# A change to a kernel

A Trainium2 kernel in raw Bass. Each change is traced through the code before it is run; then its result is given, and at the end why.

## The inputs

From the reference program:

~~~python
D_MODEL = 1024
BATCH = 1
SEQ = 256
DEPTH = 1
HEAD_DIM = 64
RMS_EPS = 1e-6
NEG_INF = -1e30
ATTN_SCALE = HEAD_DIM ** -0.5
POOL_WIDTH = 512
POOL_GROUPS = 4
POOL_GROUP_DIM = POOL_WIDTH // POOL_GROUPS
POOL_WINDOWS = (2, 4, 8, 16)
SWA_Q_HEADS = 8
SWA_KV_HEADS = 2
SWA_GROUP = SWA_Q_HEADS // SWA_KV_HEADS
SWA_WINDOW = 128
SWA_BLOCK = 128
SWA_WIDTH = SWA_Q_HEADS * HEAD_DIM
SWA_KV_WIDTH = SWA_KV_HEADS * HEAD_DIM
MOBA_HEADS = 8
MOBA_BLOCK = 256
MOBA_TOPK = 3
MOBA_Q_CHUNK = 64
MOBA_WIDTH = MOBA_HEADS * HEAD_DIM
N_BRANCH = 3
IN_SIZES = (POOL_WIDTH, POOL_WIDTH,
            SWA_WIDTH, SWA_KV_WIDTH, SWA_KV_WIDTH, SWA_WIDTH,
            MOBA_WIDTH, MOBA_WIDTH, MOBA_WIDTH, MOBA_WIDTH,
            N_BRANCH * D_MODEL)
IN_WIDTH = sum(IN_SIZES)
DEPTH_2 = 2
CHUNK = 64
LEFT_CHUNKS = 8
BAND_CHUNKS = LEFT_CHUNKS + 1
BAND = BAND_CHUNKS * CHUNK
MIX_WIDTH = D_MODEL
RWKV_WIDTH = MIX_WIDTH // 2
ATT_WIDTH = MIX_WIDTH - RWKV_WIDTH
DECAY_LORA = 64
def setup_inputs(seed=0):
    out = dict(first_inputs(seed))
    for name, value in second_inputs(seed + 1).items():
        if name != "x":
            out[name + "_2"] = value
    return out
def setup_inputs(seed=0):
    import zlib
    import numpy as np
    out = dict(_drawn_inputs(seed))
    spreads = {}
    factors = {'sink_logits': 8.0,
     'l0_a0_2': 3.565,
     'l0_k_k_2': 4.249,
     'l0_lnx_b_2': 6.618,
     'l1_pw1_b_2': 6.966,
     'l1_dw_b_2': 3.564,
     'l1_ln_b_2': 7.48,
     'l1_pw2_b_2': 4.721}
    for name, (base, spread) in spreads.items():
        noise = np.random.default_rng([zlib.crc32(name.encode()), seed]).standard_normal(out[name].shape)
        drawn = base * np.exp(spread * noise) if base else spread * noise
        out[name] = __import__('jax').numpy.asarray(drawn.astype(out[name].dtype))
    for name, factor in factors.items():
        out[name] = (out[name] * factor).astype(out[name].dtype)
    return out
~~~

## The kernel

This version passes the check below. Parts that the changes do not touch are left out, as marked.

~~~python
from contextlib import ExitStack
import math
import numpy as np
import concourse.bass as bass
from concourse import mybir
F32 = mybir.dt.float32
F32R = mybir.dt.float32r
ALU = mybir.AluOpType
ACT = mybir.ActivationFunctionType
AX_X = mybir.AxisListType.X
P = 128
T = 256
NT = T // P
DM = 1024
KC = DM // P
# ... lines 16 to 67 left out
VECS = [("norm_g", 8), ("pool_scale", 4), ("l0_norm_mix_2", 8), ("l0_shift_mu_2", 14),
        ("l0_w0_2", 4), ("l0_a0_2", 4), ("l0_k_k_2", 4), ("l0_k_a_2", 4), ("l0_r_k_2", 4),
        ("l0_lnx_w_2", 4), ("l0_lnx_b_2", 4), ("l0_norm_ffn_2", 8), ("l1_norm_mix_2", 8),
        ("l1_pw1_b_2", 16), ("l1_dw_b_2", 8), ("l1_ln_w_2", 8), ("l1_ln_b_2", 8),
# ... lines 72 to 80 left out
OUT_PIECES = ((0, 0, DM), (1, 0, DM // 2), (1, DM // 2, DM))
# ... lines 82 to 86 left out
    def use(self, name, bank=None):
# ... lines 88 to 97 left out
def plan():
# ... lines 99 to 107 left out
        for b, bank in enumerate(banks):
# ... lines 109 to 113 left out
    def heads(first, n):
        for a in range(first, first + n + 2, 2):
            if a > first:
                s.use(f"pt{a - 2}", 4), s.use(f"pt{a - 1}", 5)
            if a < first + n:
                s.use(f"sc{a}", 2), s.use(f"sc{a + 1}", 3)
            if a > first:
# ... lines 121 to 137 left out
    for m, w in enumerate(("w_proj_a", "w_proj_b", "w_proj_c")):
        t_units(f"g{m}_", "w_in", GATES + m * DM, 4)
# ... lines 140 to 206 left out
    for i in range(4):
        s.unit("T", "l1_pw1_2", 0, 256 * i, s.use(f"pa{i}"))
        s.unit("T", "l1_pw1_2", 0, DM + 256 * i, s.use(f"pb{i}"))
        s.use(f"taps{i}", 4 + i)
    s.use("taps3b", 4)
    s.use("lnc"), s.use("lnm"), s.use("lnv")
# ... lines 213 to 218 left out
GAIN = {"n0": "norm_g", "n2": "l0_norm_mix_2", "f0": "l0_norm_ffn_2", "n4": "l1_norm_mix_2",
        "f1": "l1_norm_ffn_2"}
def build(nc, A, consts_d, ext_d, out_d):
# ... lines 222 to 233 left out
    with ctx:
# ... lines 235 to 237 left out
        def E(name):
            if name not in sems:
                sems[name] = ctx.enter_context(nc.semaphore(name))
            return sems[name]
# ... lines 242 to 248 left out
        xn = sb("xn", [P, NT, DM])
# ... lines 250 to 262 left out
        NSLOT = 13
        arena = sb("arena", [P, NSLOT * 1024])
# ... lines 265 to 271 left out
        def slot(n, count=1):
            return arena[:, n * 1024:(n + count) * 1024]
        def oslot(n, count=1):
            return over[:, n * 1024:(n + count) * 1024]
        def chunks(ap):
            return ap.rearrange("p (c t) -> p c t", t=T)
        def tiles(ap):
            return ap.rearrange("p (s n) -> p s n", s=NT)
        def vcol(name, i=0):
            return vt[:, VROW[name] + i:VROW[name] + i + 1]
# ... lines 282 to 292 left out
        ax, pooled = tiles(slot(0)), chunks(slot(1))
        sz = [chunks(slot(2 + m)) for m in range(3)]
        bq, cq, ck = chunks(slot(5)), chunks(slot(6)), chunks(slot(7))
        cv = tiles(slot(8))
        bk = chunks(arena[:, 9216:9216 + 512])
        bv = tiles(arena[:, 9216 + 512:9216 + 768])
        bvt = arena[:, 9216 + 768:9216 + 1024]
        poolw = arena[:, 10240:10240 + 512].rearrange("p (g d) -> p g d", g=4)
        pool_m = arena[:, 10752:10752 + 1536]
        late = pool_m[:, 1024:1536]
        gate = chunks(slot(11, 2))
        merged = chunks(slot(0, 2))
        vrows = arena[:, 6 * 1024:6 * 1024 + P]
        dwrows = arena[:, 6 * 1024 + P:6 * 1024 + 3 * P]
# ... lines 307 to 312 left out
        band = arena[:, 4096:6144].rearrange("p (h m) -> p h m", h=8)
        extr = arena[0:8, 4 * 1024:4 * 1024 + 384]
        rT, kT, vT = chunks(slot(0)), chunks(slot(1)), chunks(slot(2))
        xwa, xg = arena[:, 3072:3072 + T], arena[:, 3072 + T:3072 + 2 * T]
        q2, k2, v2 = chunks(slot(7)), chunks(slot(8)), tiles(slot(12))
        keep = slot(9)
        lora = arena[:, 10240:10240 + 1536].rearrange("p (m n) -> p m n", m=3)
        def spare(low, c):
            return yover[:, (12 * low + c) * T:(12 * low + c + 4) * T]
        LD, aT, gT = (ap.rearrange("p c t -> p (c t)") for ap in (ytmp[:, :, :], extra_t[:, :, :], chunks(slot(6))))
# ... lines 323 to 325 left out
        bHat, kHat = rk, Lc
        Bn, Kn, Vn = tiles(slot(3)), tiles(slot(10)), tiles(slot(11))
        Z = oslot(0, 2).rearrange("p (w s h d) -> p w s h d", w=2, s=NT, h=8)
        An = Z[:, 0, :, :, :].rearrange("p s h d -> p s (h d)")
        tset = [[half for pair in places for half in (pair[:, 0:512], pair[:, 512:1024])]
                for places in ((slot(2), kHat, bHat), (slot(9), oslot(2), extra_t.rearrange("p i n -> p (i n)")))]
        WT = chunks(slot(2))
        def products(g):
            return slot((7, 9, 8, 12)[g])
        def S(c):
            place = extra_t if c < 4 else over[:, 2048:3072].rearrange("p (i n) -> p i n", i=2)
            return place[:, (c % 4) // 2, (c % 2) * 256:(c % 2) * 256 + 256]
        SA = tiles(slot(4))
        YT = chunks(LD)
        centred, ysq = chunks(spare(0, 8)), chunks(spare(1, 8))
        group_sd = thb[:, 1, 0:T]
        acc = chunks(slot(0, 2))
        upad = arena[:, 2048:2048 + 8 * UCOLS].rearrange("p (c t) -> p c t", t=UCOLS)
# ... lines 344 to 350 stand in the diff
            at = 5120 + (i % 3) * 8 * UCOLS
            return arena[:, at:at + 8 * UCOLS].rearrange("p (j q t) -> p j q t", j=2, q=4)
        def tap_blocks(i):
            return yover[:, (i % 2) * 2048:(i % 2) * 2048 + 2048].rearrange("p (g b m) -> p g b m", g=TAP_GROUPS, m=32)
        filled = [E(f"filled{b}") for b in range(8)]
        emptied = [E(f"emptied{b}") for b in range(8)]
        def bank(name):
            return banks[:, PL.uses[name][0], :]
        def wait_full(eng, name):
            b, n = PL.uses[name]
            eng.wait_ge(filled[b], n + 1)
        def wait_empty(eng, name):
            b, n = PL.uses[name]
            eng.wait_ge(emptied[b], n + 1)
        def full(name):
            return filled[PL.uses[name][0]]
        def empty(name):
            return emptied[PL.uses[name][0]]
# ... lines 369 to 387 left out
        def _(sp):
            sp.dma_start(cst[:, 0:P], consts_d[:, 0:P]).then_inc(E("ident_loaded"), 16)
            for s in range(NT):
                sp.dma_start(xn[:, s, :], A["x"][0, s * P:(s + 1) * P, :]).then_inc(E(f"x_loaded{s}"), 16)
# ... lines 392 to 401 left out
            for n, (s, a, b) in enumerate(OUT_PIECES):
                sp.wait_ge(E("out_ready"), n + 1)
                sp.dma_start(out_d[0, s * P:(s + 1) * P, a:b], xn[:, s, a:b]).then_inc(E("out_stored"), 16)
            sp.wait_ge(E("out_stored"), 16 * len(OUT_PIECES))
        @block.gpsimd
        def _(pool):
# ... lines 408 to 414 left out
            def rows_rstd():
                for t in range(NT):
# ... lines 417 to 439 left out
            pool.dma_start(gfin, bass.AP(tensor=A["final_norm_g"].tensor, offset=0, ap=[[0, P], [1, DM]]))\
# ... lines 441 to 468 left out
            for c in range(4):
                nc.gpsimd.tensor_scalar(chunks(bonus)[:, c, :], chunks(bonus)[:, c, :], vcol("l0_lnx_b_2", c), None,
                                        ALU.add).then_inc(E("bonus_shifted"), 1)
# ... lines 472 to 476 left out
            for c in range(4):
                nc.gpsimd.tensor_scalar(chunks(gT)[:, c, :], chunks(gT)[:, c, :], vcol("l0_lnx_w_2", c), None,
                                        ALU.mult).then_inc(E("gates_folded"), 1)
            rows_rstd()
            for c in range(8):
                nc.gpsimd.memset(upad[:, c, 0:PAD], 0.0).then_inc(E("pad_zeroed"), 1)
                nc.gpsimd.memset(upad[:, c, PAD + T:UCOLS], 0.0).then_inc(E("pad_zeroed"), 1)
            for i in range(4):
                if i == 1:
                    pool.dma_start(pw2b, bass.AP(tensor=A["l1_pw2_b_2"].tensor, offset=0, ap=[[0, P], [1, DM]]))\
                        .then_inc(E("pw2b_loaded"), 16)
                pool.wait_ge(E("glu"), i + 1)
                if i >= 3:
                    wait_full(pool, f"taps{i - 3}")
                for q in range(4):
                    for r in range(SHIFTS):
                        pool.dma_start(shifted(i)[32 * r:32 * r + 32, :, q, 0:UCOLS - SHIFTS],
                                       upad[32 * q:32 * q + 32, 2 * i:2 * i + 2, r:r + UCOLS - SHIFTS])\
# ... lines 495 to 509 stand in the diff
            rows_rstd()
        @block.scalar
        def _(act):
            chain = [0]
            unit = [0]
            ysplit = [0]
            def mark(ins):
                chain[0] += 1
                ins.then_inc(E("act_steps"), 1)
            def sync():
                act.wait_ge(E("act_steps"), chain[0])
            def split(u):
                if u >= NU:
                    return
                act.wait_ge(E(f"unit_loaded{u % RAWS}"), 16 * (u // RAWS + 1))
                if u >= WBUFS:
                    wait_unit_used(act, u - WBUFS)
# ... lines 527 to 530 left out
            def copy_out(dst, name, cols=512, scale=1.0):
# ... lines 532 to 535 left out
                nc.scalar.activation(dst, src, ACT.Copy, scale=scale).then_inc(empty(name), 1)
            def squares(residual=None, gain=False):
# ... lines 538 to 540 left out
                for t, c in order:
# ... lines 542 to 545 left out
                    nc.scalar.activation(scratch[:, t * DM + c * 512:t * DM + c * 512 + 512],
                                         xn[:, t, 512 * c:512 * c + 512], ACT.Square, scale=DM ** -0.5,
                                         accum_out=SS[:, 2 * t + c:2 * t + c + 1]).then_inc(E("squares_summed"), 1)
                    if gain:
                        act.wait_ge(E("gained"), 2 * c + t + 1)
                        h = slice(t * DM + c * 512, t * DM + c * 512 + 512)
                        nc.scalar.activation(slot(6, 2)[:, h], gained[:, h], ACT.Square, scale=DM ** -0.5,
                                             accum_out=SSG[:, 2 * t + c:2 * t + c + 1]).then_inc(E("squares_summed"), 1)
            def split_norm(tag):
                for q in range(4):
                    wait_full(act, f"{tag}_t{q}")
                    for i in range(2):
                        k = 2 * q + i
                        nc.scalar.activation(xh[:, k, :], bank(f"{tag}_t{q}")[:, i * T:(i + 1) * T], ACT.Copy,
                                             scale=vcol(GAIN[tag], k)).then_inc(E("norm_hi"), 1)
            def silu_tanh(name, k):
# ... lines 562 to 564 left out
                nc.scalar.activation(thb[:, k % 2, 0:512], bank(name), ACT.Tanh, scale=0.5).then_inc(E("silu_tanh"), 1)
            def split_y(chunk, n, use):
# ... lines 567 to 569 left out
                nc.scalar.activation(yh[:, chunk:chunk + n, :], chunks(ytmp[:, k % 2, 0:n * T]), ACT.Copy)\
# ... lines 571 to 627 left out
            mark(nc.scalar.activation(HSCALE, vt[:, a:a + 4], ACT.Copy, scale=0.5))
            mark(nc.scalar.activation(HW0, vt[:, b:b + 4], ACT.Copy, scale=0.5))
            mark(nc.scalar.activation(HA0, vt[:, b + 4:b + 8], ACT.Copy, scale=0.5))
            b = VROW["l1_pw1_b_2"]
            mark(nc.scalar.activation(hb, vt[:, b + 8:b + 16], ACT.Copy, scale=0.5))
            b = VROW["l1_ln_w_2"]
            mark(nc.scalar.activation(hln, vt[:, b:b + 16], ACT.Copy, scale=0.5))
            b = VROW["l0_shift_mu_2"]
            nc.scalar.activation(omu, vt[:, b:b + 14], ACT.Copy, scale=-1.0, bias=1.0).then_inc(E("vec_cols_ready"), 1)
# ... lines 637 to 680 left out
            def merged_hi(first, end):
                for k in range(first, end):
                    act.wait_ge(E("merged"), k // 2 + 1)
                    nc.scalar.activation(xh[:, k, :], merged[:, k, :], ACT.Copy, scale=0.5).then_inc(E("merged_hi"), 1)
            for m in range(3):
                for i in range(4):
# ... lines 687 to 692 left out
                    nc.scalar.activation(gate[:, 2 * i:2 * i + 2, :], chunks(bank(name)), ACT.Tanh, scale=0.5)\
# ... lines 694 to 705 left out
            for n, u in enumerate(RW_ORDER):
# ... lines 707 to 711 left out
                for j in range(2):
                    nc.scalar.activation(thb[:, n % 2, 257 * j + 1:257 * j + 257], bank(name)[:, j * T:(j + 1) * T],
                                         ACT.Copy, scale=vcol("l0_shift_mu_2", 2 * u + j)).then_inc(E("mu_part"), 1)
                if n == 0:
                    wait_empty(act, "rw6")
                    nc.scalar.activation(xwa[0:64, :], xwa[0:64, :], ACT.Tanh).then_inc(E("xw_tanh"), 1)
                    nc.scalar.activation(xg, xg, ACT.Tanh, scale=0.5).then_inc(E("xg_tanh"), 1)
                elif n == 1:
                    for tag, dst, bias in (("z", LD, HW0), ("a", aT, HA0)):
                        for i in range(2):
                            wait_full(act, f"{tag}{i}")
                            for j in range(2):
                                c = 2 * i + j
                                ins = nc.scalar.activation(chunks(dst)[:, c, :], bank(f"{tag}{i}")[:, j * T:(j + 1) * T],
                                                           ACT.Tanh, scale=0.5, bias=bias[:, c:c + 1])
# ... lines 727 to 732 left out
                elif n == 2:
                    wait_empty(act, "rw2")
                    wait_empty(act, "rw3")
                    for c in range(4):
                        mark(nc.scalar.activation(chunks(kk)[:, c, :], kT[:, c, :], ACT.Copy, scale=vcol("l0_k_k_2", c)))
                    sync()
                    nc.scalar.activation(rk, kk, ACT.Square).then_inc(E("kk_squares"), 1)
# ... lines 740 to 742 left out
                elif n == 5:
                    act.wait_ge(E("prev_log"), 1)
                    nc.scalar.activation(Pc, Lc, ACT.Exp).then_inc(E("decay_exps"), 1)
                    nc.scalar.activation(Pinv, Lc, ACT.Exp, scale=-1.0).then_inc(E("decay_exps"), 1)
# ... lines 747 to 791 left out
            def group_squares(t):
                wait_empty(act, f"gm{t}")
                nc.scalar.activation(ysq[:, :, half(t)], centred[:, :, half(t)], ACT.Square).then_inc(E("gn_squares"), 1)
            def group_deviation(t):
                wait_full(act, f"gv{t}")
                nc.scalar.activation(group_sd[:, half(t)], bank(f"gv{t}")[:, 0:P], ACT.Sqrt, scale=1.0 / HD, bias=EPSG)\
# ... lines 798 to 804 left out
            for t in range(NT):
# ... lines 806 to 809 left out
            def ffn(tag, k0, residual):
                split_norm(tag)
                squares(residual)
                for i in range(FF_STEPS + 1):
                    if i < FF_STEPS:
# ... lines 815 to 824 left out
                        nc.scalar.activation(yh[:, 2 * (i % 3):2 * (i % 3) + 2, :], chunks(ytmp[:, k % 2, :]),
                                             ACT.Square).then_inc(E("hidden_hi"), 1)
# ... lines 827 to 831 left out
            def taps_out(i):
                wait_full(act, f"taps{i}")
                for j in range(2):
                    c = 2 * i + j
                    nc.scalar.activation(acc[:, c, :], bank(f"taps{i}")[:, j * T:(j + 1) * T], ACT.Identity, scale=0.5,
                                         bias=vcol("l1_dw_b_2", c)).then_inc(empty(f"taps{i}") if j else E("convolved"), 1)
            for i in range(4):
# ... lines 839 to 843 left out
                for tag, dst, fn, scale, bias in (("pa", ytmp, ACT.Identity, 1.0, lambda c: vcol("l1_pw1_b_2", c)),
# ... lines 845 to 848 left out
                    for j in range(2):
                        ins = nc.scalar.activation(dst[:, 0, j * T:(j + 1) * T], bank(f"{tag}{i}")[:, j * T:(j + 1) * T],
                                                   fn, scale=scale, bias=bias(2 * i + j))
                        if j:
                            ins.then_inc(empty(f"{tag}{i}"), 1)
                        else:
                            mark(ins)
            taps_out(1)
            wait_full(act, "lnc")
            nc.scalar.activation(ln_shift, bank("lnc")[:, 0:T], ACT.Copy, scale=2.0 / DM).then_inc(empty("lnc"), 1)
            mark(nc.scalar.activation(NMAX[:, 0:1], EPSL, ACT.Sqrt))
            def ln_square(first, n):
                nc.scalar.activation(lnsq[:, first:first + n, :], acc[:, first:first + n, :], ACT.Square)\
                    .then_inc(E("ln_squares"), 1)
            for k in range(2):
                act.wait_ge(E("ln_centred"), k + 1)
                ln_square(2 * k, 2)
            wait_empty(act, "taps2")
            ln_square(4, 2)
            wait_empty(act, "taps3")
            ln_square(6, 1)
# ... lines 870 to 878 stand in the diff
                act.wait_ge(E("ln_divided"), c // 2 + 1)
                nc.scalar.activation(lnsq[:, c, :], acc[:, c, :], ACT.Tanh, scale=hln[:, c:c + 1],
                                     bias=hln[:, 8 + c:9 + c]).then_inc(E("ln_tanh"), 1)
            def ln_affine(c):
                act.wait_ge(E("ln_tanh"), c + 1)
                nc.scalar.activation(acc[:, c, :], acc[:, c, :], ACT.Identity, scale=vcol("l1_ln_w_2", c),
                                     bias=vcol("l1_ln_b_2", c)).then_inc(E("ln_affine"), 1)
            def ln_hi(n, first, count):
# ... lines 887 to 895 stand in the diff
            ln_tanh(6), ln_tanh(7), ln_affine(6), ln_affine(7)
            ln_hi(4, 6, 2)
            for _ in range(4):
                next_unit()
            ffn("f1", FF_STEPS, "pw")
            squares("dnf1")
        @block.vector
        def _(dve):
            chain = [0]
            unit = [0]
            ysplit = [0]
            def mark(ins):
                chain[0] += 1
                ins.then_inc(E("dve_steps"), 1)
                return chain[0]
            def sync(n=None):
                dve.wait_ge(E("dve_steps"), n or chain[0])
            def split(u):
# ... lines 914 to 918 left out
                nc.vector.tensor_tensor(wl[:, u % WBUFS, :], raw[:, u % RAWS, :], wh[:, u % WBUFS, :].bitcast(F32),
                                        ALU.subtract).then_inc(E("lo_split"), 1)
# ... lines 921 to 925 left out
            def mean_squares(t):
                dve.wait_ge(E("squares_summed"), summed[0] + 2 * t + 2)
                return nc.vector.tensor_scalar(MS[:, t:t + 1], SS[:, 2 * t:2 * t + 1], SS[:, 2 * t + 1:2 * t + 2], 1e-6,
                                               ALU.add, ALU.add)
# ... lines 930 to 933 left out
            def scale_row(t):
                nc.vector.tensor_scalar(scratch[:, t * DM:(t + 1) * DM], xn[:, t, :], rstd_of(t), None, ALU.mult)\
                    .then_inc(E("rows_scaled"), 1)
            def scale_rows():
                for t in range(NT):
                    mean_squares(t).then_inc(E("mean_square"), 1)
                for t in range(NT):
                    scale_row(t)
                summed[0] += 4
            def first_rows():
                for t in range(NT):
# ... lines 945 to 948 left out
            def squared_rstds():
                for t in range(NT):
# ... lines 951 to 954 left out
            def split_norm(tag, qs=range(4)):
                for q in qs:
                    xsplits[0] += 2
                    dve.wait_ge(E("norm_hi"), xsplits[0])
                    for i in range(2):
                        k = 2 * q + i
                        ins = nc.vector.scalar_tensor_tensor(
                            out=xl[:, k, :], in0=bank(f"{tag}_t{q}")[:, i * T:(i + 1) * T], scalar=vcol(GAIN[tag], k),
                            in1=xh[:, k, :].bitcast(F32), op0=ALU.mult, op1=ALU.subtract)
# ... lines 964 to 967 left out
            def silu(name, k):
                dve.wait_ge(E("silu_tanh"), k + 1)
                nc.vector.scalar_tensor_tensor(out=sz[k // 2][:, 2 * (k % 2):2 * (k % 2) + 2, :],
                                               in0=chunks(thb[:, k % 2, 0:512]), scalar=1.0, in1=chunks(bank(name)),
                                               op0=ALU.add, op1=ALU.mult).then_inc(empty(name), 1)
            def split_y(chunk, n):
# ... lines 974 to 976 left out
                nc.vector.tensor_tensor(yl[:, chunk:chunk + n, :], chunks(ytmp[:, k % 2, 0:n * T]),
                                        yh[:, chunk:chunk + n, :].bitcast(F32), ALU.subtract).then_inc(E("y_lo"), 1)
            def scores(a):
# ... lines 980 to 985 left out
                if a < 16:
                    mask = const("mask_swa" if a < 8 else "mask_causal")
                    nc.vector.scalar_tensor_tensor(out=buf, in0=src[:, 0:384], scalar=SCALE, in1=mask, op0=ALU.mult,
                                                   op1=ALU.add).then_inc(empty(f"sc{a}"), 1)
                else:
                    b = band[:, a - 16, :]
                    mark(nc.vector.scalar_tensor_tensor(out=buf[:, 0:P], in0=src[:, 0:P], scalar=SCALE,
                                                        in1=b[:, P - 1::-1], op0=ALU.mult, op1=ALU.add))
                    nc.vector.scalar_tensor_tensor(out=buf[:, P:384], in0=src[:, P:384], scalar=SCALE,
                                                   in1=b[:, T - 1::-1], op0=ALU.mult, op1=ALU.add)\
# ... lines 996 to 1006 left out
            def probabilities(a):
# ... lines 1008 to 1010 left out
                if a < 8:
                    mark(nc.vector.tensor_tensor(den, den, ES[:, 2 * k:2 * k + 2], ALU.add))
# ... lines 1013 to 1018 left out
            def heads_out(s, base):
# ... lines 1020 to 1027 left out
                else:
                    c = 4 + pair - base // 2
                    dve.wait_ge(E("o_hi"), pair - base // 2 + 1)
                    nc.vector.tensor_tensor(yl[:, c, :], bank(f"o{pair}")[:, 0:T], yh[:, c, :].bitcast(F32),
                                            ALU.subtract).then_inc(empty(f"o{pair}"), 1)
# ... lines 1033 to 1086 left out
            def merged_lo(first, end):
                for k in range(first, end):
                    dve.wait_ge(E("merged_hi"), k + 1)
                    nc.vector.scalar_tensor_tensor(out=xl[:, k, :], in0=merged[:, k, :], scalar=0.5,
                                                   in1=xh[:, k, :].bitcast(F32), op0=ALU.mult, op1=ALU.subtract)\
                        .then_inc(E("merged_lo"), 1)
            for m in range(3):
# ... lines 1094 to 1096 left out
                for i in range(2):
                    if m == 2 and i == 1:
                        merged_lo(0, 4)
                    for j in range(2):
# ... lines 1101 to 1104 left out
                        dst = merged[:, 2 * q:2 * q + 2, :] if m == 0 else chunks(thb[:, q % 2, 0:512])
                        nc.vector.scalar_tensor_tensor(out=dst, in0=gate[:, 2 * q:2 * q + 2, :], scalar=1.0,
                                                       in1=chunks(bank(name)), op0=ALU.add, op1=ALU.mult)\
                            .then_inc(empty(name), 1)
                        if m:
# ... lines 1110 to 1114 left out
                            nc.vector.tensor_tensor(merged[:, 2 * q:2 * q + 2, :], merged[:, 2 * q:2 * q + 2, :], dst,
                                                    ALU.add).then_inc(E("merged" if m == 2 else "gated"), 1)
# ... lines 1117 to 1120 left out
            def add_residual(tag, units=((0, 1), (2, 3)), gain=False, norm=None):
                for c in range(2):
# ... lines 1123 to 1126 left out
                    for s in range(NT):
                        name = f"{tag}{c}_{s}"
                        wait_full(dve, name)
                        nc.vector.tensor_tensor(xn[:, s, 512 * c:512 * c + 512], xn[:, s, 512 * c:512 * c + 512],
                                                bank(name), ALU.add).then_inc(empty(name), 1)
                        if gain:
                            dve.wait_ge(E("gain_loaded"), 16)
                            wait_empty(dve, name)
                            nc.vector.tensor_tensor(gained[:, s * DM + 512 * c:s * DM + 512 * c + 512],
                                                    xn[:, s, 512 * c:512 * c + 512], gfin[:, 512 * c:512 * c + 512],
# ... lines 1137 to 1141 left out
            mark(nc.vector.tensor_tensor(MS, SS[:, 0::2], SS[:, 1::2], ALU.add))
            mark(nc.vector.tensor_tensor(RSQ, SSG[:, 0::2], SSG[:, 1::2], ALU.add))
            sync()
            mark(nc.vector.tensor_scalar(MS, MS, 1e-6, None, ALU.add))
            sync()
            nc.vector.scalar_tensor_tensor(out=RSQ, in0=MS, scalar=1e-6, in1=RSQ, op0=ALU.mult, op1=ALU.add)\
# ... lines 1148 to 1150 left out
            for s in range(NT):
                nc.vector.tensor_scalar(scratch[:, s * DM:(s + 1) * DM], gained[:, s * DM:(s + 1) * DM], R12[:, s:s + 1], None,
# ... lines 1153 to 1156 left out
            for s in range(NT):
                mark(nc.vector.tensor_scalar(xn[:, s, :], gained[:, s * DM:(s + 1) * DM], RSTD[:, s:s + 1], None, ALU.mult))
            sync()
            for n, u in enumerate(RW_ORDER):
# ... lines 1161 to 1163 left out
                for j in range(2):
                    c = 2 * u + j
                    dst = (rT, kT, vT)[c // 4][:, c % 4, :] if c < 12 else (xwa, xg)[c - 12]
                    ins = nc.vector.scalar_tensor_tensor(
                        out=dst, in0=bank(name)[:, j * T:(j + 1) * T], scalar=omu[:, c:c + 1],
                        in1=thb[:, n % 2, 257 * j:257 * j + T], op0=ALU.mult, op1=ALU.add)
# ... lines 1170 to 1173 left out
                if n == 0:
                    dve.wait_ge(E("xg_tanh"), 1)
                    nc.vector.tensor_scalar(xg, xg, 1.0, 0.5, ALU.add, ALU.mult).then_inc(E("xg_ready"), 1)
                elif n == 2:
                    wait_empty(dve, "z0")
                    wait_empty(dve, "z1")
                    mark(nc.vector.tensor_scalar(LD, LD, 1.0, -0.5 * DECAY, ALU.add, ALU.mult))
                    wait_empty(dve, "a0")
                    wait_empty(dve, "a1")
                    mark(nc.vector.tensor_scalar(aT, aT, 1.0, 0.5, ALU.add, ALU.mult))
                    dve.wait_ge(E("keep_loaded"), 16)
                    sync()
                    nc.vector.tensor_tensor_scan(Lc, keep, LD, 0.0, ALU.mult, ALU.add).then_inc(E("cumulated"), 1)
                elif n == 3:
                    dve.wait_ge(E("cumulated"), 1)
                    nc.vector.tensor_tensor(Pprev, Lc, LD, ALU.subtract).then_inc(E("prev_log"), 1)
# ... lines 1190 to 1204 left out
            for c in range(4):
                mark(nc.vector.tensor_scalar(chunks(rk)[:, c, :], chunks(aT)[:, c, :], 1.0, vcol("l0_k_a_2", c),
                                             ALU.subtract, ALU.mult))
            sync()
            mark(nc.vector.scalar_tensor_tensor(out=slot(1), in0=rk, scalar=1.0, in1=slot(1), op0=ALU.add, op1=ALU.mult))
# ... lines 1210 to 1218 left out
            for c in range(4):
                nc.vector.tensor_scalar(chunks(rk)[:, c, :], chunks(rk)[:, c, :], vcol("l0_r_k_2", c), None,
# ... lines 1221 to 1265 left out
            for pair in range(2):
                for i, (name, who) in enumerate(INVERSE):
                    for g in (2 * pair, 2 * pair + 1):
# ... lines 1269 to 1284 left out
                        elif name in ("X2", "X4", "X8"):
# ... lines 1286 to 1289 left out
                            nc.vector.tensor_tensor(ts[4], ts[4], bank(use), ALU.add).then_inc(empty(use), 1)
                        elif name == "ZZ":
                            tt, par = divmod(g, 2)
                            wait_empty(dve, f"Z1_{g}")
                            nc.vector.tensor_tensor(Z[:, :, tt, par::2, :].rearrange("p w h d -> p h w d"),
                                                    bank(use).rearrange("p (h w d) -> p h w d", h=4, w=2),
                                                    ts[0].rearrange("p (h w d) -> p h w d", h=4, w=2), ALU.add)\
                                .then_inc(empty(use), 1)
                    if name == "GD":
                        for g in (2 * pair, 2 * pair + 1):
# ... lines 1300 to 1302 left out
                            nc.vector.tensor_tensor(four(ts[4]), four(ts[0]), idb, ALU.add).then_inc(E("series_begun"), 1)
# ... lines 1304 to 1311 left out
            for c in range(NCH):
# ... lines 1313 to 1320 left out
                for par in range(2):
                    use = f"sa{'eo'[par]}{c}"
                    wait_full(dve, use)
                    nc.vector.tensor_tensor(heads_of(SA[pb:pb + C, tt, :])[:, par::2, :], heads_of(bank(use)[pb:pb + C, 0:T]),
                                            Z[pb:pb + C, 1, tt, par::2, :], ALU.add).then_inc(empty(use), 1)
# ... lines 1326 to 1333 left out
                if c < NCH - 1:
                    wait_full(dve, f"st{c}")
                    sync()
                    nc.vector.tensor_tensor(S(c + 1), bank(f"st{c}")[:, 0:T], decayed, ALU.add).then_inc(empty(f"st{c}"), 1)
            def half(ap, t):
                return chunks(ap)[:, :, t * P:(t + 1) * P]
            def centre(t):
                wait_full(dve, f"gm{t}")
                wait_empty(dve, f"y{t}")
                nc.vector.scalar_tensor_tensor(out=centred[:, :, t * P:(t + 1) * P], in0=bank(f"gm{t}").rearrange("p (c t) -> p c t", c=4),
                                               scalar=-1.0 / HD, in1=half(LD, t), op0=ALU.mult, op1=ALU.add)\
                    .then_inc(empty(f"gm{t}"), 1)
# ... lines 1346 to 1355 left out
            def gate_and_shift(t):
# ... lines 1357 to 1360 left out
                nc.vector.tensor_tensor(y, y, half(bonus, t), ALU.add).then_inc(E("rwkv_out"), 1)
            def rwkv_low(t):
                dve.wait_ge(E("rwkv_hi"), t + 1)
                r = slice(t * P, (t + 1) * P)
                nc.vector.tensor_tensor(yl[:, 0:4, r], centred[:, :, r], yh[:, 0:4, r].bitcast(F32), ALU.subtract)\
                    .then_inc(E("rwkv_lo"), 1)
            centre(0)
# ... lines 1368 to 1371 left out
            centre(1)
# ... lines 1373 to 1381 left out
            def ffn(tag, k0):
                for i in range(FF_STEPS + 1):
                    if i < FF_STEPS:
# ... lines 1385 to 1390 left out
                        nc.vector.tensor_tensor(yl[:, 2 * (i % 3):2 * (i % 3) + 2, :], chunks(hid),
                                                yh[:, 2 * (i % 3):2 * (i % 3) + 2, :].bitcast(F32), ALU.subtract)\
# ... lines 1393 to 1398 left out
            def ffn_add(tag, s, c):
                name = f"dn{tag}_{2 * s + c}"
                wait_full(dve, name)
                nc.vector.scalar_tensor_tensor(out=xn[:, s, 512 * c:512 * c + 512], in0=bank(name),
                                               scalar=RSQ[:, s:s + 1], in1=xn[:, s, 512 * c:512 * c + 512],
                                               op0=ALU.mult, op1=ALU.add).then_inc(empty(name), 1)
# ... lines 1405 to 1407 left out
            split_norm("n4")
            dve.wait_ge(E("pad_zeroed"), 16)
            def glu(i):
                wait_empty(dve, f"pa{i}")
                wait_empty(dve, f"pb{i}")
                nc.vector.scalar_tensor_tensor(out=upad[:, 2 * i:2 * i + 2, PAD:PAD + T], in0=chunks(thb[:, 0, 0:512]),
                                               scalar=1.0, in1=chunks(ytmp[:, 0, :]), op0=ALU.add, op1=ALU.mult)\
                    .then_inc(E("glu"), 1)
            def build_taps(i):
                if i >= 2:
                    wait_full(dve, f"taps{i - 2}")
                weights = dwt[:, :].rearrange("p (g b o) -> p g b o", g=TAP_GROUPS, o=1)[:, :, 8 * i:8 * i + 8, :]
                eye = const("eye32").rearrange("p (a b m) -> p a b m", a=1, b=1)
                nc.vector.tensor_tensor(tap_blocks(i), eye.broadcast_to([P, TAP_GROUPS, 8, 32]),
                                        weights.broadcast_to([P, TAP_GROUPS, 8, 32]), ALU.mult)\
                    .then_inc(E("taps_built"), 1)
            for i in range(4):
# ... lines 1425 to 1452 stand in the diff
                nc.vector.scalar_tensor_tensor(out=acc[:, first:first + n, :], in0=chunks(bank(use)[:, 0:n * T]), scalar=0.5,
                                               in1=ln_late[:, first - 4:first - 4 + n, :], op0=ALU.mult, op1=ALU.subtract)\
                    .then_inc(empty(use), 1)
            late_out("taps2", 4, 2)
            wait_empty(dve, "taps2")
            nc.vector.tensor_tensor(ln_sums[:, T:2 * T], acc[:, 4, :], acc[:, 5, :], ALU.add).then_inc(E("ln_late_sum"), 1)
            sq_sums = lnsq[:, 0:2, :]
            for k in (1, 2):
                dve.wait_ge(E("ln_squares"), k + 1)
                if k == 2:
                    sync()
                mark(nc.vector.tensor_tensor(sq_sums, sq_sums, lnsq[:, 2 * k:2 * k + 2, :], ALU.add))
            sync()
            nc.vector.tensor_tensor(ln_sq_sums, lnsq[:, 0, :], lnsq[:, 1, :], ALU.add).then_inc(E("ln_square_sum"), 1)
            late_out("taps3", 6, 1)
# ... lines 1468 to 1497 stand in the diff
                nc.vector.scalar_tensor_tensor(out=xl[:, first:first + count, :], in0=lnsq[:, first:first + count, :], scalar=0.5,
                                               in1=xh[:, first:first + count, :].bitcast(F32), op0=ALU.mult,
                                               op1=ALU.subtract).then_inc(E("ln_lo"), 1)
            def ln_pair(k):
# ... lines 1502 to 1515 stand in the diff
            ln_lo(4, 6, 2)
            add_residual("pw", norm="f1")
            split_norm("f1", (2, 3))
            ffn("f1", FF_STEPS)
            dve.wait_ge(E("gain_loaded"), 32)
            def scale_out(t, a, b):
                nc.vector.scalar_tensor_tensor(out=xn[:, t, a:b], in0=xn[:, t, a:b], scalar=RSTD[:, t:t + 1],
                                               in1=gfin[:, a:b], op0=ALU.mult, op1=ALU.mult).then_inc(E("out_ready"), 1)
            ffn_add("f1", 0, 0), ffn_add("f1", 0, 1)
            mean_squares(0).then_inc(E("mean_square"), 1)
            ffn_add("f1", 1, 0), ffn_add("f1", 1, 1)
            rstd_of(0)
            scale_out(0, 0, DM)
            mean_squares(1).then_inc(E("mean_square"), 1)
            rstd_of(1)
            scale_out(1, 0, DM // 2)
            scale_out(1, DM // 2, DM)
        @block.tensor
        def _(pe):
# ... lines 1535 to 1593 left out
            def nat_unit(names, half, ah=xh, al=xl, source=None, turn=None, part=None):
# ... lines 1595 to 1601 left out
                order = [(s, k) for s in (range(NT) if part is None else (part,)) for k in range(4)]
                if source == "ln":
                    order = [(s, k) for k in range(4) for s in range(NT)]
# ... lines 1605 to 1616 left out
            def first_unit(names):
# ... lines 1618 to 1622 left out
                for left, right, start in ((xh, h, True), (xh, l, False), (xl, h, False)):
                    if right is l:
                        pe.wait_ge(E("lo_split"), u + 1)
                    for k in range(4):
# ... lines 1627 to 1630 left out
                        for s in range(NT):
# ... lines 1632 to 1642 left out
            def norm_transposes(tag):
                for s in range(NT):
                    rows_scaled[0] += 1
                    pe.wait_ge(E("rows_scaled"), rows_scaled[0])
                    for q in range(4):
                        out = take(f"{tag}_t{q}") if s == 0 else bank(f"{tag}_t{q}")
                        for i in range(2):
                            k = 2 * q + i
                            ins = nc.tensor.transpose(out[:, i * T + s * P:i * T + s * P + P],
                                                      scratch[:, s * DM + k * P:s * DM + k * P + P], ident)
                        if s:
                            give(ins, f"{tag}_t{q}")
            def row_transposes(tag, residual, c):
                for q in (2 * c, 2 * c + 1):
                    out = take(f"{tag}_t{q}")
                    for s in range(NT):
                        wait_empty(pe, f"{residual}{c}_{s}")
                        for i in range(2):
                            k = 2 * q + i
                            ins = nc.tensor.transpose(out[:, i * T + s * P:i * T + s * P + P],
                                                      xn[:, s, k * P:k * P + P], ident)
                    give(ins, f"{tag}_t{q}")
            def heads_step(s, base, n):
                first = (base + s) // 2 * 2
                if s % 2 == 0 and s:
                    for a in (first - 2, first - 1):
# ... lines 1669 to 1673 left out
                if s % 2 == 0 and s < n:
                    outs = [take(f"sc{first + par}") for par in range(2)]
                    for r in range(2):
                        for par in range(2):
                            q, k, _ = head_views(first + par)
                            if r == 0:
                                mm(outs[par][:, 0:P], q[:, 0:P], k[:, 0:P], start=True, stop=True)
                            else:
                                give(mm(outs[par][:, P:384], q[:, P:T], k, start=True, stop=True), f"sc{first + par}")
                if s % 2 and s > 1:
                    for a in (first - 2, first - 1):
                        wait_empty(pe, f"pt{a}")
                    name = f"o{first // 2 - 1}"
                    out = take(name)
                    for r in range(2):
                        for par in range(2):
                            a = first - 2 + par
# ... lines 1691 to 1748 left out
            for name in ("bz0", "bz1", "cq0", "cq1", "ck0", "ck1"):
                t_unit(name)
                if name == "bz0":
                    out = take("bv")
                    wait_empty(pe, "bkv")
                    for s in range(NT):
# ... lines 1755 to 1794 left out
            def transposes(name, src):
                for tt in range(NT):
# ... lines 1797 to 1849 left out
            for pair in range(2):
                for at, (name, _) in enumerate(INVERSE):
                    for g in (2 * pair, 2 * pair + 1):
# ... lines 1853 to 1857 left out
                        elif name in ("AV", "Z1") and g < 2:
                            for t2 in range(NT):
# ... lines 1860 to 1890 left out
            for tt in range(NT):
# ... lines 1892 to 1898 left out
            for name in ("kn", "bn"):
                for t2 in range(NT):
# ... lines 1901 to 2024 left out
            def ffn(tag, k0):
                for i in range(FF_STEPS + 1):
# ... lines 2027 to 2032 left out
                    h, l = w_views(u, DM)
                    pe.wait_ge(E("hidden_lo"), k0 + j + 1)
                    buf = 2 * (j % 3)
                    for s in range(NT):
# ... lines 2037 to 2056 left out
            def conv_half(i, j, use, first, last):
                out = take(use) if first else bank(use)
                cols = slice(0, T) if first else slice(T, 2 * T)
# ... lines 2060 to 2074 left out
            conv_half(2, 0, "taps2", True, False)
            pe.wait_ge(E("ln_early_sum"), 1)
            give(mm(take("lnc")[:, 0:T], ones, ln_sums[:, 0:T], start=True, stop=True), "lnc")
            conv_half(2, 1, "taps2", False, True)
            pe.wait_ge(E("taps_built"), 4)
            pe.wait_ge(E("rows_shifted0"), 512)
            conv_half(3, 0, "taps3", True, True)
            sums, squares = take("lnm")[:, 0:T], take("lnv")[:, 0:T]
# ... lines 2083 to 2086 left out
            conv_half(3, 1, "taps3b", True, True)
            wait_empty(pe, "taps3")
            mm(sums, ones, acc[:, 6, :], start=False, stop=False)
            pe.wait_ge(E("ln_squares"), 4)
            mm(squares, ones, lnsq[:, 6, :], start=False, stop=False)
            wait_empty(pe, "taps3b")
            give(mm(sums, ones, acc[:, 7, :], start=False, stop=True), "lnm")
            pe.wait_ge(E("ln_squares"), 5)
# ... lines 2095 to 2097 left out
_OUT = ((1, T, DM), "float32")
# ... lines 2099 to 2113 left out
~~~

## The check

Each version is built for the chip and then run in the instruction-level simulator with its race detector on. The run must end, and the outputs must be finite and agree with the reference within bounds. A version can fail by a data race, a semaphore race, a deadlock, NaN or inf, wrong values, a read of memory that it has not written, or a refusal by the build. The simulator fills memory that was never written with NaN and refuses most reads of bytes that still belong to an earlier tile.

## Change 1, to the kernel above

~~~diff
--- before.py
+++ after.py
@@ -344,7 +344,7 @@
         lnsq = chunks(slot(8, 2))
         ln_sums, ln_sq_sums = arena[:, 7424:7936], arena[:, 7936:7936 + T]
         ln_shift = arena[:, 10240:10240 + T]
-        ln_late = chunks(arena[:, 10496:10496 + 4 * T])
+        ln_late = chunks(arena[:, 2048:2048 + 4 * T])
         lnsd, ln_mean_sq, ln_rest = (arena[:, 11520 + i * T:11520 + (i + 1) * T] for i in range(3))
         pw2b = yover[:, 4096:5120]
         def shifted(i):
@@ -495,15 +495,10 @@
                             .then_inc(E(f"rows_shifted{i % 3}"), 16)
             wait_empty(pool, "lnm")
             rest2 = ln_rest.rearrange("p (o t) -> p o t", o=1).broadcast_to([P, 2, T])
-            for k in range(2, 4):
-                if k == 2:
-                    wait_empty(pool, "taps2")
-                else:
-                    wait_empty(pool, "taps3"), wait_empty(pool, "taps3b")
-                pool.wait_ge(E("ln_squares"), 3 if k == 2 else 5)
-                wait_full(pool, "lnm")
-                nc.gpsimd.tensor_tensor(acc[:, 2 * k:2 * k + 2, :], acc[:, 2 * k:2 * k + 2, :], rest2, ALU.subtract)\
-                    .then_inc(E("ln_late_centred"), 1)
+            pool.wait_ge(E("ln_deviation"), 1)
+            pool.wait_ge(E("ln_centred"), 2)
+            pool.wait_ge(E("ln_squares"), 2)
+            nc.gpsimd.tensor_tensor(acc[:, 2:4, :], acc[:, 2:4, :], rest2, ALU.subtract).then_inc(E("ln_pool_centred"), 1)
             pool.wait_ge(E("ln_lo"), 5)
             pool.dma_start(gfin, bass.AP(tensor=A["final_norm_2"].tensor, offset=0, ap=[[0, P], [1, DM]]))\
                 .then_inc(E("gain_loaded"), 16)
@@ -870,9 +865,8 @@
             wait_empty(act, "taps3b")
             ln_square(7, 1)
             wait_full(act, "lnm")
+            nc.scalar.activation(ln_mean_sq, bank("lnm")[:, 0:T], ACT.Square, scale=1.0 / DM).then_inc(E("ln_mean_sq"), 1)
             nc.scalar.activation(ln_rest, bank("lnm")[:, 0:T], ACT.Copy, scale=1.0 / DM).then_inc(empty("lnm"), 1)
-            wait_empty(act, "lnm")
-            nc.scalar.activation(ln_mean_sq, ln_rest, ACT.Square).then_inc(E("ln_mean_sq"), 1)
             wait_empty(act, "lnv")
             nc.scalar.activation(lnsd, lnsd, ACT.Sqrt, bias=EPSL).then_inc(E("ln_deviation"), 1)
             def ln_tanh(c):
@@ -887,9 +881,9 @@
                 act.wait_ge(E("ln_silu"), n + 1)
                 nc.scalar.activation(xh[:, first:first + count, :], lnsq[:, first:first + count, :], ACT.Copy, scale=0.5)\
                     .then_inc(E("ln_hi"), 1)
-            ln_tanh(0), ln_tanh(1)
+            ln_tanh(0), ln_tanh(1), ln_tanh(2)
             ln_hi(0, 0, 1), ln_hi(1, 1, 1)
-            ln_tanh(2), ln_tanh(3), ln_affine(2), ln_affine(3)
+            ln_tanh(3), ln_affine(2), ln_affine(3)
             ln_hi(2, 2, 2)
             ln_tanh(4), ln_tanh(5), ln_affine(4), ln_affine(5)
             ln_hi(3, 4, 2)
@@ -1425,28 +1419,29 @@
                 next_unit()
                 next_unit()
                 glu(i)
-                build_taps(i)
+                if i < 3:
+                    build_taps(i)
             def on_pairs(col):
                 return col.rearrange("p (o t) -> p o t", o=1).broadcast_to([P, 2, T])
             def pair(k):
                 return acc[:, 2 * k:2 * k + 2, :]
             def two_halves(ap):
                 mark(nc.vector.tensor_tensor(ap[:, 0:T], ap[:, 0:T], ap[:, T:2 * T], ALU.add))
-            dve.wait_ge(E("pw2b_loaded"), 16)
-            for s in range(NT):
-                mark(nc.vector.tensor_tensor(xn[:, s, :], xn[:, s, :], pw2b, ALU.add))
             wait_empty(dve, "taps0"), wait_empty(dve, "taps1")
             wait_full(dve, "taps1")
             mark(nc.vector.tensor_tensor(chunks(ln_sums), pair(0), pair(1), ALU.add))
             sync()
             nc.vector.tensor_tensor(ln_sums[:, 0:T], ln_sums[:, 0:T], ln_sums[:, T:2 * T], ALU.add).then_inc(E("ln_early_sum"), 1)
+            build_taps(3)
             wait_empty(dve, "lnc")
             for k in range(2):
                 nc.vector.tensor_tensor(pair(k), pair(k), on_pairs(ln_shift), ALU.subtract).then_inc(E("ln_centred"), 1)
-            wait_full(dve, "taps2")
             for c in range(4):
                 ins = nc.vector.tensor_scalar(ln_late[:, c, :], ln_shift, vcol("l1_dw_b_2", 4 + c), None, ALU.subtract)
                 mark(ins)
+            dve.wait_ge(E("pw2b_loaded"), 16)
+            for s in range(NT):
+                mark(nc.vector.tensor_tensor(xn[:, s, :], xn[:, s, :], pw2b, ALU.add))
             sync()
             def late_out(use, first, n):
                 wait_full(dve, use)
@@ -1468,30 +1463,28 @@
             late_out("taps3b", 7, 1)
             def centre(k):
                 nc.vector.tensor_tensor(pair(k), pair(k), on_pairs(ln_rest), ALU.subtract).then_inc(E("ln_centred"), 1)
-            wait_empty(dve, "lnm")
-            dve.wait_ge(E("ln_squares"), 2)
-            centre(0)
             wait_full(dve, "lnv")
             dve.wait_ge(E("ln_mean_sq"), 1)
             nc.vector.scalar_tensor_tensor(out=lnsd, in0=bank("lnv")[:, 0:T], scalar=1.0 / DM, in1=ln_mean_sq, op0=ALU.mult,
                                            op1=ALU.subtract).then_inc(empty("lnv"), 1)
-            centre(1)
+            wait_empty(dve, "lnm")
+            dve.wait_ge(E("ln_squares"), 5)
+            centre(0)
             dve.wait_ge(E("ln_deviation"), 1)
             mark(nc.vector.reciprocal(lnsd, lnsd))
             sync()
             def ln_divide(k):
-                if k < 2:
-                    dve.wait_ge(E("ln_centred"), k + 3)
+                if k == 1:
+                    dve.wait_ge(E("ln_pool_centred"), 1)
                 else:
-                    dve.wait_ge(E("ln_late_centred"), k - 1)
+                    dve.wait_ge(E("ln_centred"), (3, 0, 4, 5)[k])
                 nc.vector.tensor_tensor(pair(k), pair(k), on_pairs(lnsd), ALU.mult).then_inc(E("ln_divided"), 1)
             def ln_affine(c):
-                dve.wait_ge(E("ln_tanh"), c + 1)
-                mark(nc.vector.tensor_scalar(acc[:, c, :], acc[:, c, :], vcol("l1_ln_w_2", c), vcol("l1_ln_b_2", c),
-                                             ALU.mult, ALU.add))
-            def ln_silu(first, n):
+                return mark(nc.vector.tensor_scalar(ln_late[:, c, :], acc[:, c, :], vcol("l1_ln_w_2", c), vcol("l1_ln_b_2", c),
+                                                    ALU.mult, ALU.add))
+            def ln_silu(first, n, affine=acc):
                 nc.vector.scalar_tensor_tensor(out=lnsq[:, first:first + n, :], in0=lnsq[:, first:first + n, :], scalar=1.0,
-                                               in1=acc[:, first:first + n, :], op0=ALU.add, op1=ALU.mult)\
+                                               in1=affine[:, first:first + n, :], op0=ALU.add, op1=ALU.mult)\
                     .then_inc(E("ln_silu"), 1)
             def ln_lo(n, first, count):
                 dve.wait_ge(E("ln_hi"), n + 1)
@@ -1502,14 +1495,18 @@
                 dve.wait_ge(E("ln_affine"), 2 * k)
                 ln_silu(2 * k, 2)
             ln_divide(0)
-            ln_affine(0), sync(), ln_silu(0, 1)
-            ln_affine(1), sync(), ln_silu(1, 1)
             ln_divide(1)
+            dve.wait_ge(E("ln_divided"), 1)
+            steps = [ln_affine(c) for c in range(2)]
+            for c in range(2):
+                dve.wait_ge(E("ln_tanh"), c + 1)
+                sync(steps[c])
+                ln_silu(c, 1, ln_late)
             ln_lo(0, 0, 1), ln_lo(1, 1, 1)
-            ln_divide(2)
+            centre(2), ln_divide(2)
             ln_pair(1)
             ln_lo(2, 2, 2)
-            ln_divide(3)
+            centre(3), ln_divide(3)
             ln_pair(2)
             ln_lo(3, 4, 2)
             ln_pair(3)
~~~

### Trace

1. Hunks, in order.
 - `ln_late` moves from arena 10496:11520 to 2048:3072.
 - Pool: the two late centrings (`ln_late_centred`) go. One subtract on `acc[:, 2:4, :]` arrives, with waits on `ln_deviation`, `ln_centred`, `ln_squares` and an increment of `ln_pool_centred`.
 - Scalar: `ln_mean_sq` is now taken from `bank("lnm")`, before the `ln_rest` copy. A wait on `lnm` empty goes.
 - Scalar: `ln_tanh(2)` moves ahead of `ln_hi(0..1)`.
 - Vector: `build_taps(3)` moves after `ln_early_sum`, the `pw2b` additions move after the `ln_late` fill, and `wait_full(dve, "taps2")` goes.
 - Vector: `centre(0)` follows the variance; `centre(1)` goes; `ln_divide` gets new thresholds; `ln_affine` writes `ln_late`; `ln_silu` takes an operand.
 - Vector: the tail order changes, with `centre(2)` and `centre(3)` added.

2. Does `ln_late` at 2048:3072 hit live bytes? `acc` is `slot(0, 2)`, 0:2048, so it ends where `ln_late` starts. `upad` starts at 2048 with 8*UCOLS columns. `ln_sums` at 7424 must sit beyond `shifted(0)`, which suggests 8*UCOLS up to 2304, UCOLS about 288. Then 2048:3072 covers `upad` chunks 0 to 2 and part of 3. Chunks 0..3 are the sources of the shift DMAs for i=0 and i=1; chunk 4 starts near 3200, beyond the new range.

3. Are those DMAs finished when the Vector engine writes `ln_late`? The engine has passed `wait_empty(dve, "taps0"), wait_empty(dve, "taps1")` and `wait_full(dve, "taps1")`. The visible wait `pe.wait_ge(E("rows_shifted0"), 512)` for i=3 fits 4 q x SHIFTS x 16 = 256 per round with SHIFTS at 4. The corresponding waits for i=0 and 1 are in omitted lines 2037 to 2056. Those halves consume `shifted(0)` and `shifted(1)`, so their filled signals follow the full DMA counts if that consumption is ordered at all. The Trainium skill's DMA page says that only the full increment means the data landed, which is the count form seen. The `upad` pads are covered by `dve.wait_ge(E("pad_zeroed"), 16)`, and `glu` writes are from the same engine, with the DMAs waiting on `glu` in between. This closes, subject to the omitted lines.

4. What did `wait_full(dve, "taps2")` protect? `shifted(2)` lies near 9728:12032, halves 9728:10880 and 10880:12032. Old `ln_late` reached 11520, inside the half that `conv_half(2, 1, ...)` reads. The new place is not in it. `ln_shift` (10240:10496) and `lnsq` (up to 10240) are in the first half, read by `conv_half(2, 0, ...)` before `lnc` is given; their writers wait on `lnc` full or on `ln_centred`, which follows `lnc` empty. `late_out` still has its own `wait_full(dve, use)`. Closed.

5. Does delaying `build_taps(3)` deadlock? Its wait is `wait_full` on `taps1`, already met. The tensor engine runs `conv_half(2, 0)`, waits `ln_early_sum` 1, gives `lnc`, runs `conv_half(2, 1)`, and only then `pe.wait_ge(E("taps_built"), 4)`. `build_taps(3)` follows the instruction that increments `ln_early_sum` and waits for nothing later. `tap_blocks(3)` uses yover 2048:4096, last read by `taps1`; `pw2b` begins at 4096. No cycle.

6. `pw2b` additions: `wait_ge(E("pw2b_loaded"), 16)` still precedes them. They are marked, and the following `sync()` uses `chain[0]`, covering both them and the four `ln_late` writes. The first `late_out("taps2", 4, 2)` reads `ln_late[:, 0:2]` after that. `xn` is next needed in `add_residual("pw")`, much later on the same engine. Closed.

7. Scalar statistics. `Square` with scale 1/DM of the sum gives the mean squared; 1/1024 is a power of two, so the value matches squaring `ln_rest`. A float32 PSUM read is legal for this engine. The bank is released by the second read only. Can the tensor engine reuse the bank during the first? The skill's TensorE page gives ScalarE a strict FIFO queue, and the next read carries `empty(lnm)`. Besides, `ln_mean_sq` is waited by the Vector engine before it frees `lnv`. `ln_mean_sq` (11776:12032) overlaps `shifted(2)`, whose readers precede `lnm` full. The removed `wait_empty(act, "lnm")` ordered only the old read of `ln_rest`, now gone.

8. Vector variance order: `wait_full` on `lnv`, `ln_mean_sq` 1, the `lnsd` write, then `lnm` empty, `ln_squares` 5, `centre(0)`, `ln_deviation` 1, reciprocal, `sync()`. The scalar engine reaches `lnm` full after `ln_square(7, 1)`, increment number 5 (2-chunk squares 1, 2, 3, then 4 and 5), and waits for nothing produced after `lnv` is freed except the `lnsd` it takes. No cycle.

9. Pool subtract on `acc[:, 2:4, :]`. The readers and writers to order: the Vector engine's first centring of pair 1 (`ln_centred` 2), the scalar square of chunks 2:4 (`ln_squares` 2), and `ln_rest` (`wait_empty(pool, "lnm")`). All three are waited. Both inputs are SBUF, so the GpSimd ban on PSUM does not apply. `ln_centred` is incremented by the Vector engine alone, so a value of 3 cannot arrive without 2.

10. `ln_centred` by hand: early k=0 and 1 give 2, `centre(0)` 3, `centre(2)` 4, `centre(3)` 5. `(3, 0, 4, 5)[k]` at k=0, 2, 3 reads 3, 4, 5. Pair 1 uses `ln_pool_centred` 1. Each pair is centred by the final shift exactly once: 0, 2, 3 by Vector, 1 by Pool.

11. Is `acc` ready for `centre(2)` and `centre(3)`, a read after write on the Vector engine? The skill says a same-engine read after write needs a semaphore. `ln_squares` 5 comes from the scalar engine after `wait_empty(act, "taps3b")`, and 3 and 4 after `taps2` and `taps3`, so all late outputs have completed. Tensor reads of `acc[:, 6, :]` and `acc[:, 7, :]` end before `lnm` full, covered by `lnm` empty. Closed.

12. First pair. `ln_divide(0)`, `ln_divide(1)`, then `ln_divided` 1. Could that wait be met by the second increment only? The increments come from one in-order engine, so 1 means pair 0. `ln_affine(0)`, `ln_affine(1)` read `acc` and write `ln_late[:, 0]` and `[:, 1]`, whose reader `late_out("taps2")` completed at `wait_empty(dve, "taps2")`. Writing elsewhere removes the conflict with the scalar `ln_tanh` reading `acc`, which is why the earlier `ln_tanh` wait may go. `mark` returns `chain[0]`, so `sync(steps[c])` names the right write. `ln_silu(c, 1, ln_late)` waits `ln_tanh` c+1 and indexes chunk c. Good values.

13. Cycle check on the tail. Scalar: tanh 0, 1, 2 (needs `ln_divided` 2), hi 0, hi 1 (`ln_silu` 1, 2), tanh 3, affine 2, 3, hi 2. Vector issues divide 1 before either silu, and that needs only Pool, which needs nothing from the tail. `ln_lo(0)`, `ln_lo(1)` wait for hi, then `centre(2), ln_divide(2)` gives `ln_divided` 3, `ln_pair(1)` waits `ln_affine` 2, met by affine 2 and 3. Hi 2 needs `ln_silu` 3, from that pair. Scalar tanh 4 then finds 3. The last trip: `ln_divide(3)` gives 4 for tanh 6, `ln_pair(3)` waits 6. `ln_lo` totals 5, meeting Pool's wait.

14. Early tanh 2 overwrites `lnsq[:, 2, :]`; the square-sum reader finished before `lnv`, which precedes `ln_divided`. In-place scalar affine on chunks 2 to 7 still waits its own tanh.

15. Nothing found fails. The riskiest new access is `ln_late` over `upad`, closed by the `taps0`/`taps1` waits after the shift DMAs are consumed. Some doubt remains only in the omitted convolution waits. The forecast is a pass.

Verdict before the run: it passes the check (chance of passing: 88 in 100).

### Result

The version passed the check.

## Why change 1 passed

A near version failed with a data race:

~~~text
RaceCondition: Single-core race (core 0)
WRITE(arena) without proper synchronization with prior op READ(arena) which is PE instruction #4924, but this WRITE is only synchronized with PE instructions through #4923.
Prior Instruction I-9015 :  PE Matmult out=[dt.float32@banks_set+3328:[[4096, 32], [1, 256]]] in=[dt.float32@arena_set+10880:[[13312, 128], [1, 256]], dt.float32@yover_set+128:[[6144, 128], [1, 32]]] start_tensor_calc=True stop_tensor_calc=False tile_size=(128, 32) tile_position=(0, 0) 
[cut]
~~~

From that version to this one:

~~~diff
--- before.py
+++ after.py
@@ -345,5 +345,5 @@
         ln_sums, ln_sq_sums = arena[:, 7424:7936], arena[:, 7936:7936 + T]
         ln_shift = arena[:, 10240:10240 + T]
-        ln_late = chunks(arena[:, 10496:10496 + 4 * T])
+        ln_late = chunks(arena[:, 2048:2048 + 4 * T])
         lnsd, ln_mean_sq, ln_rest = (arena[:, 11520 + i * T:11520 + (i + 1) * T] for i in range(3))
         pw2b = yover[:, 4096:5120]
~~~

`ln_late` could most easily have broken. The change drops `wait_full(dve, "taps2")` from before the four writes that fill it. At that point the furthest tensor-engine work that the Vector engine has waited for is `lnc`, through `wait_empty(dve, "lnc")`. The tensor engine gives `lnc` before `conv_half(2, 1, "taps2", False, True)`, so that convolution may still be running.

The near version keeps `ln_late` at 10496:11520. Its message names a matmul that reads arena 10880 for 256 columns and writes banks offset 3328 = 6 x 512 + 256. That is the second half of bank 6, where `s.use(f"taps{i}", 4 + i)` puts `taps2`. The stationary offset 128 is block 4, so j = 1 and q = 0. Then 5120 + 20 x UCOLS = 10880 gives UCOLS = 288. The writer is likely the fill of chunk 1, 10752:11008. The instruction just before, #4923, is likely the `lnc` matmul.

The passing line is `ln_late = chunks(arena[:, 2048:2048 + 4 * T])`. It lies in `upad` chunks 0 to 3, whose shift DMAs feed `taps0` and `taps1`, both waited earlier. In the kernel before the change, `wait_full(dve, "taps2")` protected the old place. The deciding rule, that a write must be ordered after the earlier read, comes from the message.

The trace in hindsight. The forecast was right. Step 4 decided it: it asked what the removed `wait_full(dve, "taps2")` had protected, placed old `ln_late` inside the half 10880:12032 read by `conv_half(2, 1, ...)`, and saw that the new place avoids it. The near version's message confirms the address 10880 that step 4 gave and the width 288 that step 2 estimated. Step 3 rested on the left-out convolution waits for the first two shift rounds, and step 14 on the left-out wait before the square sums; the pass supports both in the simulator. The chip itself is not run.

To carry over. When a change removes a semaphore wait ahead of writes into a reused arena, compute which ranges other engines may still be reading at that point, and check that each written buffer lies outside them or is ordered by an earlier wait.
